# A change to a kernel

A Trainium2 kernel in raw Bass. Each change is traced through the code before it is run; then its result is given, and at the end why.

## The inputs

From the reference program:

~~~python
D_MODEL = 1024
BATCH = 1
SEQ = 512
DEPTH = 1
N_META = 16
HEAD_DIM = 64
SB_HEADS = D_MODEL // (2 * HEAD_DIM)
RW_HEADS = D_MODEL // (2 * HEAD_DIM)
SB_WIDTH = SB_HEADS * HEAD_DIM
RW_WIDTH = RW_HEADS * HEAD_DIM
DECAY_LORA = 64
AAA_LORA = 64
GATE_LORA = 128
RW_SHIFT_WIDTH = 3 * RW_WIDTH + DECAY_LORA + AAA_LORA + GATE_LORA
P_IN = 3 * SB_WIDTH + RW_SHIFT_WIDTH + 2 * D_MODEL
D_FF = -(-8 * D_MODEL // (3 * 256)) * 256
Q_BLOCK = 128
RMS_EPS = 1e-6
GN_EPS = 64e-5
kernel_name = 'hybrid_stickbreak_rwkv7_block'
_drawn_inputs = setup_inputs
def setup_inputs(seed: int = 0) -> dict:
    key = jax.random.key(seed)
    ks = jax.random.split(key, 26)
    nrm = lambda k, shape, s: jax.random.normal(k, shape, jnp.float32) * s
    L = DEPTH
    return {
        'x': nrm(ks[0], (BATCH, SEQ, D_MODEL), 1.0),
        'meta_tokens': nrm(ks[1], (N_META, D_MODEL), 1.0),
        'norm_mix_pre': 1.0 + nrm(ks[2], (L, D_MODEL), 0.05),
        'norm_mix_post': 1.0 + nrm(ks[3], (L, D_MODEL), 0.05),
        'w_in': nrm(ks[4], (L, D_MODEL, P_IN), D_MODEL ** -0.5),
        'rw_shift_mu': jax.random.uniform(ks[5], (L, RW_SHIFT_WIDTH), jnp.float32),
        'rw_decay_up': nrm(ks[6], (L, DECAY_LORA, RW_WIDTH), 0.5 * DECAY_LORA ** -0.5),
        'rw_decay_base': jax.random.uniform(ks[7], (L, RW_WIDTH), jnp.float32, -6.0, -1.0),
        'rw_aaa_up': nrm(ks[8], (L, AAA_LORA, RW_WIDTH), AAA_LORA ** -0.5),
        'rw_aaa_base': nrm(ks[9], (L, RW_WIDTH), 0.1),
        'rw_gate_up': nrm(ks[10], (L, GATE_LORA, RW_WIDTH), GATE_LORA ** -0.5),
        'rw_k_k': 0.85 + nrm(ks[11], (L, RW_WIDTH), 0.1),
        'rw_k_a': 1.0 + nrm(ks[12], (L, RW_WIDTH), 0.1),
        'rw_r_k': nrm(ks[13], (L, RW_HEADS, HEAD_DIM), 0.1),
        'rw_ln_gain': 1.0 + nrm(ks[14], (L, RW_WIDTH), 0.05),
        'rw_ln_bias': nrm(ks[15], (L, RW_WIDTH), 0.02),
        'w_branch_sb': nrm(ks[16], (L, SB_WIDTH, D_MODEL), SB_WIDTH ** -0.5),
        'w_branch_rw': nrm(ks[17], (L, RW_WIDTH, D_MODEL), RW_WIDTH ** -0.5),
        'w_out': nrm(ks[18], (L, D_MODEL, D_MODEL), D_MODEL ** -0.5),
        'norm_ffn_pre': 1.0 + nrm(ks[19], (L, D_MODEL), 0.05),
        'norm_ffn_post': 1.0 + nrm(ks[20], (L, D_MODEL), 0.05),
        'w_ffn_gate': nrm(ks[21], (L, D_MODEL, D_FF), D_MODEL ** -0.5),
        'w_ffn_up': nrm(ks[22], (L, D_MODEL, D_FF), D_MODEL ** -0.5),
        'w_ffn_down': nrm(ks[23], (L, D_FF, D_MODEL), D_FF ** -0.5),
    }
def setup_inputs(seed=0):
    import zlib
    import numpy as np
    out = dict(_drawn_inputs(seed))
    spreads = {}
    factors = {'rw_decay_up': 5.002, 'rw_aaa_base': 2.815, 'rw_ln_bias': 5.548}
    for name, (base, spread) in spreads.items():
        noise = np.random.default_rng([zlib.crc32(name.encode()), seed]).standard_normal(out[name].shape)
        drawn = base * np.exp(spread * noise) if base else spread * noise
        out[name] = __import__('jax').numpy.asarray(drawn.astype(out[name].dtype))
    for name, factor in factors.items():
        out[name] = (out[name] * factor).astype(out[name].dtype)
    return out
~~~

## The kernel

This version passes the check below. Parts that the changes do not touch are left out, as marked.

~~~python
from contextlib import ExitStack
import concourse.bass as bass
from concourse import mybir
F32 = mybir.dt.float32
F32R = mybir.dt.float32r
U8 = mybir.dt.uint8
ALU = mybir.AluOpType
ACT = mybir.ActivationFunctionType
P = 128
D = 1024
SEQ = 512
META = 16
T = META + SEQ
# ... lines 14 to 17 left out
C = 64
# ... lines 19 to 24 left out
QB = SEQ // P
# ... lines 26 to 34 left out
K_ID, K_TRI, K_CTRI, K_TM, K_BLK, K_LT, K_LE, K_IST, K_CEN, K_RST = 0, 128, 256, 384, 512, 640, 704, 768, 832, 896
NK = K_RST + T
NB = LEVELS * C
RAW = 4
SPL = 2
BLOCKS = (4, 0, 1, 2, 3)
# ... lines 41 to 52 left out
U_FFN = U_OUT + KT
# ... lines 54 to 56 left out
assert U_FFN % SPL == 0 and 2 * FT % RAW == 0 and RAW % SPL == 0
# ... lines 58 to 62 left out
POST_ITEMS = {"lb": ([], [], [], ["lb0", "lb1", "lb2", "lb3"]),
# ... lines 64 to 68 left out
              "out": ([], [], ["out0", "out1"], []), "round": ([], ["hi0", "hi1"], [], ["lo0", "lo1"])}
# ... lines 70 to 82 left out
def tail_steps(lists):
    return [f"{s}{t - i}" for t in range(QB + len(lists) - 1) for i, steps in enumerate(lists)
            if 0 <= t - i < QB for s in steps]
# ... lines 86 to 90 left out
TAIL_FFN = ["silu", "act", "hi", "lo"]
# ... lines 92 to 95 left out
def after(steps, n, step):
    return n * len(steps) + steps.index(step) + 1
LAST_C = NC_ - 1
FIRST_LEVELS = META.bit_length() - 1
KINDS = {"i": "inv", "s": "seq", "a": "att", "h": "sum", "m": "meta", "g": "gate", "u": "unit"}
def order(text):
    return [(KINDS[t[0]], int(t[1:t.index(".")]), t[t.index(".") + 1:]) for t in text.split()]
def signals(steps):
# ... lines 104 to 122 stand in the diff
h0.ln0 i0.xt2 i0.w3 h0.w1 g1.hi a1.z2 h1.exp1 i0.xt3 i0.w4 a1.z1 h1.ln1 h0.w0 i0.xt4 i0.w5 h1.exp0 h1.ln0 g2.hi
a1.z0 s0.sa h1.w1 i1.w1 i1.xt0 h2.exp1 h2.ln1 g3.hi h1.w0 i1.w2 i1.xt1 h2.exp0 h2.ln0 s1.kh s1.bh a0.wm i1.xt2
i1.w3 h2.w1 g4.hi s1.z i1.w4 s1.sa i1.xt3 h3.exp1 h3.ln1 a0.o s1.out i1.w5 i1.xt4 h2.w0 h3.exp0 s2.kh s2.bh
a2.z2 h3.ln0 s2.z i2.xt0 s2.sa i2.w1 a2.z1 h3.w1 s2.out i2.w2 i2.xt1 h4.exp1 h3.w0 h4.ln1 i2.w3 s3.bh s3.kh
i2.xt2 a2.z0 m1.exp h4.exp0 s3.z a1.wm h4.ln0 s3.sa m1.ln i2.w4 i2.xt3 s3.out g5.hi a1.o h4.w1 i2.xt4 i2.w5
h5.exp1 s4.bh s4.kh a3.z2 h5.ln1 s4.z h4.w0 s4.sa a3.z1 i3.xt0 i3.w1 s4.out h5.exp0 h5.ln0 i3.xt1 i3.w2 a3.z0
s5.kh s5.bh h5.w1 g6.hi s5.z h6.exp1 i3.xt2 s5.sa i3.w3 h6.ln1 h5.w0 s5.out h6.exp0 i3.w4 i3.xt3 a2.wm h6.ln0
g7.hi s6.kh s6.bh i3.xt4 i3.w5 h6.w1 s6.z s6.sa i4.xt0 i4.w1 h7.exp1 s6.out h6.w0 h7.ln1 i4.w2 i4.xt1 h7.exp0
g8.hi s7.kh s7.bh h7.ln0 s7.z i4.xt2 i4.w3 s7.sa h7.w1 g9.hi s7.out i4.xt3 i4.w4 h7.w0 a3.wm a2.o i4.xt4 i4.w5
s8.z a3.o s8.sa s8.out
# ... lines 133 to 151 stand in the diff
a2.m2 a2.m3 a2.m1 s3.bh s3.kh a2.m0 s4.bh s4.kh i3.ident a3.m3 a3.m2 a3.m1 s5.kh s5.bh a3.m0 s6.bh s6.kh
i4.ident s7.kh s7.bh
""")
MIX_PE, MIX_ACT, MIX_DVE, MIX_POOL = (signals(t) for t in (ORDER_PE, ORDER_ACT, ORDER_DVE, ORDER_POOL))
def upto(steps, kind, n, step):
    return steps.index((kind, n, step)) + 1
def last_of(steps, kind, n, names):
    return max(upto(steps, kind, n, t) for t in names)
def build(nc, x, meta, w_in, w_sb, w_rw, w_out, w_g, w_u, w_d, decay_up, aaa_up, gate_up,
          vecs, g_mix_pre, g_mix_post, g_ffn_pre, g_ffn_post, kf, kb, out):
    with ExitStack() as ctx:
        def sem(name):
            return ctx.enter_context(nc.semaphore(name))
        base = (nc.sbuf_base + 31) // 32 * 32
        end = nc.sbuf_usable_end
        cursor = [base]
        def sb(name, shape, dt=F32):
            size = 1
            for n in shape[1:]:
                size *= n
            size *= 1 if dt == U8 else 4
            t = nc.alloc_sbuf_tensor_at(name, shape, dt, offset=cursor[0])
            cursor[0] += (size + 31) // 32 * 32
            assert cursor[0] <= end, (name, cursor[0], end)
            return t
        raw = [sb(f"w_raw{i}", [P, 1024]) for i in range(RAW)]
# ... lines 178 to 181 left out
        consts_at = cursor[0]
        consts = sb("consts", [P, NK])
        bytes_ = sb("byte_masks", [P, NB], U8)
        vcol = sb("vec_cols", [P, NVEC + 4])
        small = sb("small", [P, 32])
        gup = sb("gate_up_w", [P, 512])
        ident = consts[:, K_ID:K_ID + P]
        blk = consts[:, K_BLK:K_BLK + P]
        st_lt = consts[:, K_LT:K_LT + C]
        st_id = consts[:, K_IST:K_IST + C]
        st_le = consts[:, K_LE:K_LE + C]
        reset = consts[:, K_RST:K_RST + T]
        fixed_end = cursor[0]
        cursor[0] = consts_at + 4 * K_TRI
# ... lines 196 to 201 stand in the diff
        ffn_at = cursor[0]
        cursor[0] = ffn_at - 2 * KT * T * 4
        held_hi = [sb(f"wd_hi{i}", [P, 1024], F32R) for i in range(HELD - SPL)]
        held_lo = [sb(f"wd_lo{i}", [P, 1024], F32R) for i in range(HELD - SPL)]
        assert cursor[0] <= ffn_at
        cursor[0] = ffn_at
        qT = sb("qT", [P, PAIRS, SEQ])
        kv_at = cursor[0]
        kT = sb("kT", [P, PAIRS, T])
        vtok_at = cursor[0]
        vtok = sb("v_tok", [P, QB, 512])
        vmeta = sb("v_meta", [P, 2, HD])
        ar = sb("a_r", [P, 2, PAIRS, TP])
        bk_at = cursor[0]
# ... lines 216 to 220 left out
        bonus_at = cursor[0]
        bonus = sb("bonus", [P, PAIRS, SEQ])
        mix_at = cursor[0]
# ... lines 224 to 229 left out
        norm_end = cursor[0]
        cursor[0] = mix_at
# ... lines 232 to 250 left out
        cursor[0] = max(cursor[0], norm_end)
# ... lines 252 to 255 left out
        cursor[0] = ffn_at
# ... lines 257 to 260 left out
        cursor[0] = vtok_at
        ksq_hi = sb("k_sq_hi", [P, T], F32R)
        cursor[0] = prep_end
        cursor[0] = bonus_at
# ... lines 265 to 268 left out
        aab, xx, ww = (batch(n) for n in ("aab", "x_inv", "w_inv"))
        gate_raw = [sb("gate_raw0", [P, SEQ])]
        xt = [batch(f"xt{i}") for i in range(2)]
        arb, aak, ark, bh, kh, v_tm, z_st, sa_st, s_st = (
            st(n) for n in ("arb", "aak", "ark", "bh", "kh", "v_tm", "z_st", "sa_st", "s_st"))
        NS = 1280
# ... lines 275 to 279 left out
        cursor[0] = sp_at
        sp_lo = sb("softplus_lo", [P, NS], F32R)
        spm_lo = sb("meta_softplus_lo", [P, SEQ], F32R)
        sp_hi = sb("softplus_hi", [P, NS], F32R)
        spm_hi = sb("meta_softplus_hi", [P, SEQ], F32R)
        gate_raw.append(sb("gate_raw1", [P, SEQ]))
        cursor[0] = mix_at
# ... lines 287 to 290 left out
        cursor[0] = kv_at
        osb_hi = sb("osb_hi", [P, PAIRS, SEQ], F32R)
        osb_lo = sb("osb_lo", [P, PAIRS, SEQ], F32R)
        cursor[0] = bk_at
        orw_hi = sb("orw_hi", [P, PAIRS, SEQ], F32R)
        orw_lo = sb("orw_lo", [P, PAIRS, SEQ], F32R)
        cursor[0] = mix_at
# ... lines 298 to 320 left out
        psum = ctx.enter_context(nc.psum_tensor("psum", [P, 8, 512], F32))
# ... lines 322 to 327 left out
        def sides(b, c0, m, n=C, n0=0, n1=C):
# ... lines 329 to 369 left out
        tri_ok = sem("tri_ok")
        mix_zero = sem("mix_zero")
        mix_pe, mix_act, mix_dve, mix_pool = (sem(f"mix_{e}") for e in ("pe", "act", "dve", "pool"))
# ... lines 373 to 438 left out
        def lo_unit(dve, u):
            dve.wait_ge(w_hi_done, u + 1)
            hi, lo = split(u)
            nc.vector.tensor_sub(lo[:], raw[u % RAW][:], hi[:].bitcast(F32)).then_inc(w_split, 1)
        def products(u, w0, outs, xh, xl, kts, last=False):
            hi, lo = w_hi[u % SPL], w_lo[u % SPL]
# ... lines 445 to 453 left out
        WIDTH = [SEQ - P * j for j in range(QB)]
        OFF = [sum(WIDTH[:j]) for j in range(QB + 1)]
        PART = (slice(0, OFF[2]), slice(OFF[2], NS))
        SPAN = {0: slice(0, OFF[1]), 1: slice(OFF[1], OFF[2]), 2: slice(OFF[2], NS)}
        IB, SB_ = 0, 2
        CBANK, QBANKS, GBANK = 4, (5, 6), 7
# ... lines 460 to 626 left out
        def _(act):
# ... lines 628 to 646 left out
            def block_hi(i):
                c0, width = norm_cols(BLOCKS[i])
# ... lines 649 to 669 left out
            s_.activation(vcol[:, 0:NVEC], psum[:, 7, 0:NVEC], ACT.Copy).then_inc(vec_ok, 1)
            hi_unit(act, 2)
            n_shift = 0
            for u, (kind, f, p) in enumerate(ORDER):
# ... lines 674 to 726 left out
                if 19 <= u < 23:
# ... lines 728 to 731 left out
                    s_.activation(vmeta[two, o // 2, :], psum[two, 5, 0:HD], ACT.Copy).then_inc(v_out, 1)
            act.wait_ge(mix_zero, N_ZERO)
            for kind, n, s in ORDER_ACT:
                c = h = n
                if kind == "inv":
                    m = 2 * len(BATCHES[n])
                    j = int(s[-1])
                    if s[0] == "w":
                        act.wait_ge(mix_pe, last_of(MIX_PE, "inv", n, (f"W{j}", f"R{j - 1}")))
                        s_.activation(ww[:, :, 0:m, :], sides(IB, 0, m), ACT.Copy).then_inc(mix_act, 1)
                    else:
                        act.wait_ge(mix_pe, last_of(MIX_PE, "inv", n, (f"W{j + 1}", f"R{j}")))
                        s_.activation(xt[n % 2][:, :, 0:m, :], sides(IB, 256, m), ACT.Copy).then_inc(mix_act, 1)
                if kind == "seq":
                    if s in ("bh", "kh"):
                        act.wait_ge(mix_pe, last_of(MIX_PE, "seq", c, ("T0", "T1", "T2")))
                        dst, c0 = {"bh": (bh, 0), "kh": (kh, 128)}[s]
                        s_.activation(by_side(dst[:]), sides(SB_, c0, 2), ACT.Copy).then_inc(mix_act, 1)
                    if s == "z":
                        act.wait_ge(mix_pe, upto(MIX_PE, "seq", c, "Z"))
                        s_.activation(by_side(z_st[:]), sides(SB_, 0, 2), ACT.Copy).then_inc(mix_act, 1)
                    if s == "sa":
                        act.wait_ge(mix_pe, upto(MIX_PE, "seq", c, "SA"))
                        s_.activation(by_side(sa_st[:]), sides(SB_, 0, 2), ACT.Copy).then_inc(mix_act, 1)
                    if s == "out":
                        act.wait_ge(mix_pe, last_of(MIX_PE, "seq", c, ("OUT",) if c == LAST_C else ("OUT", "S")))
# ... lines 758 to 760 left out
                if kind == "meta":
# ... lines 762 to 764 left out
                    if s == "exp":
                        act.wait_ge(mix_dve, upto(MIX_DVE, "meta", n, "min"))
# ... lines 767 to 769 left out
                        s_.activation(spm_[:], spm_[:], ACT.Ln, bias=1.0).then_inc(mix_act, 1)
                if kind == "sum":
                    z_h = zs[h // 2 % 2][:, h % 2, :]
                    if s[:3] == "exp":
                        act.wait_ge(mix_dve, upto(MIX_DVE, "sum", h, f"min{s[3]}"))
                        part = sp_[:, PART[int(s[3])]]
                        s_.activation(part, part, ACT.Exp).then_inc(mix_act, 1)
                    if s[:2] == "ln":
                        act.wait_ge(mix_act, upto(MIX_ACT, "sum", h, f"exp{s[2]}"))
# ... lines 779 to 785 stand in the diff
                        act.wait_ge(mix_dve, last_of(MIX_DVE, "sum", h, ("s0", "s1")))
                        w = z_h[:, PART[0]]
                        s_.activation(w, w, ACT.Exp).then_inc(mix_act, 1)
                if kind == "att":
                    if s[0] == "z":
                        j = int(s[1])
                        act.wait_ge(mix_pe, upto(MIX_PE, "att", n, f"Q{j}"))
                        d = zs[n % 2][:, :, SPAN[j]]
                        s_.activation(d, psum[:, QBANKS[0]:QBANKS[0] + 2, 0:d.shape[2]], ACT.Copy).then_inc(mix_act, 1)
                    if s == "wm":
                        for h in (2 * n, 2 * n + 1):
                            act.wait_ge(mix_dve, upto(MIX_DVE, "sum", h, "s4"))
                        w = zm[n // 2][64 * (n % 2):64 * (n % 2) + 64, :]
                        s_.activation(w, w, ACT.Exp).then_inc(mix_act, 1)
                    if s == "o":
                        act.wait_ge(mix_pe, upto(MIX_PE, "att", n, "O"))
# ... lines 802 to 888 left out
            with act.Fori(0, N_FFN_LOOP) as i:
                for s in range(RAW):
                    u0 = U_FFN + s
                    if s % 2 == 0:
                        t = s // 2
                        act.wait_ge(w_used, i * RAW + (u0 + 1))
# ... lines 895 to 897 left out
                    act.wait_ge(w_used, i * RAW + (u0 + 2))
                    act.wait_ge(w_in_raw[v % RAW], i * 16 + landed(v))
                    s_.activation(w_hi[v % SPL][:], raw[v % RAW][:], ACT.Copy).then_inc(w_hi_done, 1)
            for k in range(3, FT):
                hi_unit(act, U_DOWN + k)
            for t, b in enumerate(DOWN_ORDER):
                for h, part in enumerate("ab"):
                    act.wait_ge(blocks_done, QB - 1 + 2 * t + h + 1)
# ... lines 906 to 912 left out
        def _(dve):
            v_ = nc.vector
            def norm_lo(n, width, c0, b=None):
                b = 4 + n % 4 if b is None else b
                for h in range(2):
                    dve.wait_ge(n_hi, n + h + 1)
                    v_.tensor_sub(h_lo[:, 4 * h:4 * h + 4, c0:c0 + width], quads(b + h, width),
                                  h_hi[:, 4 * h:4 * h + 4, c0:c0 + width].bitcast(F32)).then_inc(n_lo, 1)
            def mean(i):
                b = BLOCKS[i]
                dve.wait_ge(n_sq, i + 1)
                v_.tensor_scalar(small[:, 8 + b:9 + b], small[:, b:b + 1], 1.0 / D, RMS_EPS,
                                 ALU.mult, ALU.add).then_inc(n_dve, 1)
# ... lines 926 to 937 left out
            def block_lo(i):
                c0, width = norm_cols(BLOCKS[i])
# ... lines 940 to 959 left out
            v_.tensor_scalar(vcol[:, NVEC:NVEC + PAIRS], vcol[:, V_KA:V_KA + PAIRS], -1.0, 1.0,
                             ALU.mult, ALU.add).then_inc(vec_ok, 1)
# ... lines 962 to 966 left out
            for u, (kind, f, p) in enumerate(ORDER):
                if kind in ("xwa", "xg", "r", "k", "v"):
# ... lines 969 to 979 left out
                    v_.scalar_tensor_tensor(dst, diff[:], vcol[:, mu:mu + 1], st[:, 1:T + 1],
                                            ALU.mult, ALU.add).then_inc(shifted, 1)
# ... lines 982 to 985 left out
                if q - 1 in range(PAIRS) and step == 0:
                    dve.wait_ge(bonus_pe, q)
                    m = HALF - META
                    v_.tensor_mul(bonus[:, q - 1, 0:m], psum[:, 6, META:HALF], vv[:, q - 1, C:C + m])
                    v_.tensor_mul(bonus[:, q - 1, m:SEQ], psum[:, 7, 0:HALF], vv[:, q - 1, C + m:TP]).then_inc(bonus_dve, 1)
# ... lines 991 to 995 left out
                if q in range(PAIRS) and step == 1:
# ... lines 997 to 1002 left out
                    v_.tensor_tensor_scan(csum[:], reset, sig_w[:], 0.0, ALU.mult, ALU.add).then_inc(prep_dve, 1)
# ... lines 1004 to 1006 left out
                if q in range(PAIRS) and step == 2:
# ... lines 1008 to 1011 left out
                    v_.tensor_scalar(kmod[:], a_gate[:], vcol[:, V_KA + q:V_KA + q + 1],
                                     vcol[:, NVEC + q:NVEC + q + 1], ALU.mult, ALU.add).then_inc(prep_dve, 1)
                    dve.wait_ge(prep_dve, after(PREP_DVE, q, "k_a"))
                    v_.tensor_mul(kmod[:], kmod[:], kp[q % 2][:]).then_inc(prep_dve, 1)
                    dve.wait_ge(prep_dve, after(PREP_DVE, q, "kmod"))
                    v_.scalar_tensor_tensor(rkp[:], rp[q % 2][:], vcol[:, V_RK + q:V_RK + q + 1], kmod[:],
                                            ALU.mult, ALU.mult).then_inc(prep_dve, 1)
                    dve.wait_ge(prep_dve, after(PREP_DVE, q, "rk"))
                    v_.tensor_copy(rk_hi[:], rkp[:]).then_inc(prep_dve, 1)
                if q in range(PAIRS) and step == 3:
                    dve.wait_ge(prep_act, after(PREP_ACT, q, "exc"))
                    v_.tensor_mul(ar[:, 0, q, PAD:TP], kkn[:], p_exc[:]).then_inc(prep_dve, 1)
# ... lines 1024 to 1029 stand in the diff
                return ap.unsqueeze(1).unsqueeze(1).to_broadcast([P, 2, m, ap.shape[1]])
            for kind, n, s in ORDER_DVE:
                c = h = n
                if kind == "inv":
                    m = 2 * len(BATCHES[n])
                    if s in ("x0", "aab"):
                        dve.wait_ge(mix_pe, last_of(MIX_PE, "inv", n, ("A", "L")))
                    if s == "aab":
                        v_.tensor_tensor(aab[:, :, 0:m, :], sides(IB, 0, m), sides_of(st_lt, m), ALU.mult).then_inc(mix_dve, 1)
# ... lines 1039 to 1047 left out
                if kind == "seq":
                    if s in ("aak", "ark", "arb"):
                        dve.wait_ge(mix_pe, last_of(MIX_PE, "seq", c, ("F", "RB") if c else ("F",)))
                    if s == "aak":
                        v_.tensor_tensor(by_side(aak[:]), sides(SB_, 0, 2, P), sides_of(st_lt, 2), ALU.mult).then_inc(mix_dve, 1)
                    if s == "ark":
                        v_.tensor_tensor(by_side(ark[:]), sides(SB_, 0, 2, P, C, P), sides_of(st_le, 2), ALU.mult).then_inc(mix_dve, 1)
                    if s == "arb":
                        v_.tensor_tensor(by_side(arb[:]), sides(SB_, 256, 2), sides_of(st_le, 2), ALU.mult).then_inc(mix_dve, 1)
                    if s == "v":
                        dve.wait_ge(mix_pe, upto(MIX_PE, "seq", c, "T2"))
                        if c != LAST_C:
                            dve.wait_ge(mix_act, last_of(MIX_ACT, "seq", c, ("bh", "kh")))
                        v_.tensor_copy(by_side(v_tm[:]), sides(SB_, 256, 2)).then_inc(mix_dve, 1)
                    if s == "decay":
                        dve.wait_ge(mix_pe, upto(MIX_PE, "seq", c, "SA"))
                        pcb = pc[:, :, c:c + 1].to_broadcast([P, PAIRS, C])
                        v_.tensor_tensor(z_st[:], s_st[:], pcb, ALU.mult).then_inc(mix_dve, 1)
                    if s == "s":
                        if c:
                            dve.wait_ge(mix_act, upto(MIX_ACT, "seq", c, "out"))
                        else:
                            dve.wait_ge(mix_pe, upto(MIX_PE, "seq", c, "S"))
                        dve.wait_ge(mix_dve, upto(MIX_DVE, "seq", c, "decay"))
                        v_.tensor_tensor(by_side(s_st[:]), sides(SB_, 128, 2), by_side(z_st[:]), ALU.add).then_inc(mix_dve, 1)
                if kind == "gate":
                    if s == "raw":
# ... lines 1075 to 1080 left out
                if kind == "meta":
                    if s == "min":
                        dve.wait_ge(mix_act, upto(MIX_ACT, "meta", n, "z"))
                        if n:
                            dve.wait_ge(mix_pe, upto(MIX_PE, "sum", 4 * n - 1, "C4"))
# ... lines 1086 to 1089 left out
                    if s == "hi":
                        dve.wait_ge(mix_dve, upto(MIX_DVE, "meta", n, "max"))
                        v_.tensor_copy(spm_hi[:], spm_[:]).then_inc(mix_dve, 1)
                    if s == "lo":
                        dve.wait_ge(mix_dve, upto(MIX_DVE, "meta", n, "hi"))
                        v_.tensor_sub(spm_lo[:], spm_[:], spm_hi[:].bitcast(F32)).then_inc(mix_dve, 1)
                if kind == "sum":
                    p = h // 2
                    z_h = zs[p % 2][:, h % 2, :]
                    if s == "min1":
                        dve.wait_ge(mix_act, upto(MIX_ACT, "att", p, "z2"))
                        dve.wait_ge(mix_pool, last_of(MIX_POOL, "att", p, ("m2", "m3")))
                        if h:
                            dve.wait_ge(mix_pe, upto(MIX_PE, "sum", h - 1, "C1"))
                        v_.tensor_scalar(sp_[:, PART[1]], z_h[:, PART[1]], BIG_Z, None, ALU.min).then_inc(mix_dve, 1)
                    if s == "min0":
                        dve.wait_ge(mix_act, last_of(MIX_ACT, "att", p, ("z0", "z1")))
                        dve.wait_ge(mix_pool, last_of(MIX_POOL, "att", p, ("m0", "m1")))
                        if h:
                            dve.wait_ge(mix_pe, upto(MIX_PE, "sum", h - 1, "C4"))
                        v_.tensor_scalar(sp_[:, PART[0]], z_h[:, PART[0]], BIG_Z, None, ALU.min).then_inc(mix_dve, 1)
                    if s[:3] == "max":
                        part = PART[int(s[3])]
                        dve.wait_ge(mix_act, upto(MIX_ACT, "sum", h, f"ln{s[3]}"))
                        v_.tensor_tensor(sp_[:, part], sp_[:, part], z_h[:, part], ALU.max).then_inc(mix_dve, 1)
                    if s[:2] == "hi":
                        part = PART[int(s[2])]
                        dve.wait_ge(mix_dve, upto(MIX_DVE, "sum", h, f"max{s[2]}"))
                        v_.tensor_copy(sp_hi[:, part], sp_[:, part]).then_inc(mix_dve, 1)
                    if s[:2] == "lo":
                        part = PART[int(s[2])]
                        dve.wait_ge(mix_dve, upto(MIX_DVE, "sum", h, f"hi{s[2]}"))
                        v_.tensor_sub(sp_lo[:, part], sp_[:, part], sp_hi[:, part].bitcast(F32)).then_inc(mix_dve, 1)
# ... lines 1123 to 1129 stand in the diff
                            d = zm[h // 4][meta_rows(h), :]
                            v_.tensor_tensor(d, d, psum[meta_rows(h), CBANK, :], ALU.subtract).then_inc(mix_dve, 1)
            for kind, i in LATE:
                if kind in ("recip0", "recip1"):
                    q = int(kind[5])
                    dve.wait_ge(post_act, upto(POST_ACT, "post", i, f"root{q}"))
                    y = yrs[2 * i + q][:]
                    v_.reciprocal(y, y).then_inc(post_dve, 1)
# ... lines 1138 to 1148 left out
                if kind == "out":
                    for q in range(2):
                        dve.wait_ge(post_dve, upto(POST_DVE, "post", i, f"add{q}"))
                        dve.wait_ge(post_pe, upto(POST_PE, "post", i, f"gate{q}"))
                        if i:
                            dve.wait_ge(post_pool, upto(POST_POOL, "post", i - 1, f"lo{q}"))
# ... lines 1155 to 1180 left out
            def out_gain(n):
# ... lines 1182 to 1188 left out
                v_.tensor_scalar(small[:, 12 + b:13 + b], small[:, b:b + 1], 1.0 / D, RMS_EPS,
                                 ALU.mult, ALU.add).then_inc(tail_dve, 1)
                v_.tensor_mul(ztok[b][:, 0:512], bank(OUT_BANKS[b]), grows[:, 0, 0:512]).then_inc(tail_dve, 1)
            def out_norm(n):
# ... lines 1193 to 1195 left out
                v_.scalar_tensor_tensor(resid[:, b, :], ztok[b][:], small[:, 24 + b:25 + b], resid[:, b, :],
                                        ALU.mult, ALU.add).then_inc(tail_dve, 1)
# ... lines 1198 to 1209 left out
            dve.wait_ge(resid_in, 16 * QB)
# ... lines 1211 to 1226 left out
            with dve.Fori(0, N_FFN_LOOP) as i:
                per = 2 * len(TAIL_FFN)
                for s in range(RAW):
                    u0 = U_FFN + s
                    v = u0 + 2
                    dve.wait_ge(w_hi_done, i * RAW + (v + 1))
                    v_.tensor_sub(w_lo[v % SPL][:], raw[v % RAW][:], w_hi[v % SPL][:].bitcast(F32)).then_inc(w_split, 1)
                    if s % 2 == 1:
# ... lines 1235 to 1245 left out
                        v_.tensor_tensor(act_lo[:, bass.ds(tile, 1), :], ffn_u[t][:].unsqueeze(1),
                                         act_hi[:, bass.ds(tile, 1), :].bitcast(F32),
                                         ALU.subtract).then_inc(tail_dve, 1)
            for k in range(2, FT):
                lo_unit(dve, U_DOWN + k)
            for t, b in enumerate(DOWN_ORDER):
                for h, part in enumerate("ab"):
                    c = slice(512 * h, 512 * h + 512)
                    dve.wait_ge(tail_act, len(TAIL_1_ACT) + TAIL_2_ACT.index(f"sq_{part}{t}") + 1)
# ... lines 1255 to 1265 left out
        def _(pe):
            t_ = nc.tensor
# ... lines 1268 to 1276 left out
            def unit_part(u, ks, o, c0, c1):
                hi, lo = split(u)
# ... lines 1279 to 1383 left out
            def heads(bnk, c0, n, moved, terms, opened=0, apart=None):
                rest = terms[opened:]
# ... lines 1386 to 1396 left out
            def quarter(bnk, c0, turned, moved, k0, w, m):
                for q in range(2):
                    for p in (q, 2 + q):
                        for hd in range(2):
                            k = rows(p, hd, turned).start + k0
                            o = rows(p, hd, moved).start + C // 2 - k0
                            x0 = c0 + p % 2 * C + k0
# ... lines 1404 to 1418 left out
            def gate_piece(u, j):
                hi, lo = split(u)
# ... lines 1421 to 1429 left out
            for kind, n, s in ORDER_PE:
                c = h = n
                if kind == "gate":
                    j = int(s[1])
                    if j == 0:
                        pe.wait_ge(w_split, U_MIX + n + 1)
                        if n:
                            pe.wait_ge(mix_dve, upto(MIX_DVE, "gate", n - 1, "raw"))
# ... lines 1438 to 1440 left out
                if kind == "unit":
                    pe.wait_ge(w_split, U_MIX + EARLY + 1)
                    pe.wait_ge(mix_dve, upto(MIX_DVE, "inv", len(BATCHES) - 1, f"x{LAST}"))
                    products(U_MIX + EARLY, 0, [(bank(0), (META, T))], h_hi, h_lo, range(KT)).then_inc(w_used, 1)
                if kind == "inv":
                    chunks = BATCHES[n]
                    x_t = xt[n % 2]
                    if s == "A":
                        if n:
                            pe.wait_ge(mix_dve, upto(MIX_DVE, "inv", n - 1, f"x{LAST}"))
# ... lines 1451 to 1455 left out
                    if s[0] in "WR":
                        j = int(s[1]) - (s[0] == "W")
                        pe.wait_ge(mix_dve, last_of(MIX_DVE, "inv", n, ("aab", "x0") if j == 0 else (f"x{j}",)))
# ... lines 1459 to 1465 left out
                    if s[0] == "Y":
                        j = int(s[1])
                        pe.wait_ge(mix_act, last_of(MIX_ACT, "inv", n, (f"w{j}", f"xt{j - 1}")))
# ... lines 1469 to 1476 left out
                if kind == "seq":
                    if s == "F":
# ... lines 1479 to 1482 left out
                        else:
                            if c > 1:
                                pe.wait_ge(mix_act, upto(MIX_ACT, "seq", c - 1, "out"))
                            pe.wait_ge(mix_dve, upto(MIX_DVE, "seq", c - 1, "s"))
# ... lines 1487 to 1489 left out
                    if s in ("T0", "T1", "T2"):
                        pe.wait_ge(mix_dve, last_of(MIX_DVE, "seq", c, ("aak", "ark", "arb") if c else ("aak",)))
                        if c != LAST_C:
                            pe.wait_ge(mix_pool, last_of(MIX_POOL, "seq", c, ("bh", "kh")))
                        t = (bt, kt, vv)[int(s[1])]
                        mm = heads(SB_, 128 * int(s[1]), C, 1,
                                   [(0, lambda k, p: t[k, p, cols(c)], centring if s == "T2" else identity)])
                    if s == "Z1":
                        pe.wait_ge(mix_dve, upto(MIX_DVE, "seq", c, "v"))
                        mm = opening(SB_, 0, C, 0, (0, a_c, whole(s_st)))
                    if s == "Z":
                        fresh = (1, whole(aak), whole(v_tm))
                        if c:
                            pe.wait_ge(mix_pe, upto(MIX_PE, "seq", c, "Z1"))
                            mm = heads(SB_, 0, C, 0, [(0, a_c, whole(s_st)), fresh], opened=1)
                        else:
                            pe.wait_ge(mix_dve, upto(MIX_DVE, "seq", c, "v"))
                            mm = heads(SB_, 0, C, 0, [fresh])
                    if s == "SA":
                        b, e = divmod(c, 2)
                        pe.wait_ge(mix_act, upto(MIX_ACT, "seq", c, "z"))
                        pe.wait_ge(mix_dve, upto(MIX_DVE, "inv", b, f"x{LAST}"))
                        mm = heads(SB_, 0, C, 1, [(0, of_batch(xt[b % 2], e), whole(z_st))])
                    if s == "OUT1":
                        pe.wait_ge(mix_act, upto(MIX_ACT, "seq", c, "sa"))
                        mm = opening(SB_, 0, C, 0, (0, whole(s_st), r_c))
                    if s == "OUT":
                        fresh = [(1, whole(v_tm), whole(ark)), (1, whole(sa_st), whole(arb))]
                        pe.wait_ge(mix_pe, upto(MIX_PE, "seq", c, "OUT1"))
                        mm = heads(SB_, 0, C, 0, [(0, whole(s_st), r_c)] + fresh, opened=1)
                    if s == "S":
# ... lines 1521 to 1524 left out
                if kind == "meta":
# ... lines 1526 to 1528 left out
                    for q in range(2):
                        mm = t_.matmul(psum[64 * q:64 * q + 64, QBANKS[0], :], km[:, 2 * n + q, :], qT[:, 2 * n + q, :],
                                       start=True, stop=True)
                    mm.then_inc(mix_pe, 1)
                if kind == "att" and s[0] == "Q":
# ... lines 1534 to 1538 left out
                            pe.wait_ge(mix_act, upto(MIX_ACT, "att", n - 2, "o"))
                    else:
                        pe.wait_ge(mix_act, upto(MIX_ACT, "att", n, f"z{j + 1}"))
                    for t in ((0,), (1,), (2, 3))[j]:
                        k0, c0 = META + P * t, OFF[t] - OFF[j]
                        for hr in range(2):
                            mm = t_.matmul(psum[:, QBANKS[hr], c0:c0 + WIDTH[t]], kT[head(hr), n, k0:k0 + P],
                                           qT[head(hr), n, SEQ - WIDTH[t]:SEQ], start=(t == j), stop=True,
                                           skip_group_check=True)
# ... lines 1548 to 1579 stand in the diff
                    pe.wait_ge(mix_act, last_of(MIX_ACT, "sum", 2 * n + 1, ("w1", "w0")))
                    pe.wait_ge(mix_act, upto(MIX_ACT, "att", n, "wm"))
                    if n + 1 < PAIRS:
                        pe.wait_ge(mix_act, upto(MIX_ACT, "att", n + 1, "z0"))
                    else:
                        pe.wait_ge(mix_act, upto(MIX_ACT, "att", n - 1, "o"))
                    for hr in range(2):
                        m = meta_rows(2 * n + hr)
                        t_.matmul(psum[head(hr), QBANKS[1], :], vmeta[m, n // 2, :], zm[n // 2][m, :],
                                  start=True, stop=False)
                    for j in range(QB):
                        for hr in range(2):
                            v0 = (2 * n + hr) * HD
                            mm = t_.matmul(psum[head(hr), QBANKS[1], SEQ - WIDTH[j]:SEQ], vtok[:, j, v0:v0 + HD],
                                           zs[n % 2][:, hr, OFF[j]:OFF[j] + WIDTH[j]], start=False, stop=(j == QB - 1))
                    mm.then_inc(mix_pe, 1)
            for kind, i in LATE:
                if kind == "osb":
                    pe.wait_ge(mix_act, len(MIX_ACT))
                    pe.wait_ge(mix_dve, len(MIX_DVE))
                if kind == "var":
                    for q in range(2):
# ... lines 1602 to 1604 left out
                        t_.matmul(bank(6 + q), blk, ysq[q][:], start=True, stop=True).then_inc(post_pe, 1)
                if kind == "gates":
                    for q in range(2):
                        f0 = (2 * i + q) * P
                        t_.matmul(bank(2 + 2 * i + q), gup[:, f0:f0 + P], sg[:, META:T], start=True, stop=True).then_inc(post_pe, 1)
# ... lines 1610 to 1666 left out
            def ffn_part(s, ks, c0, c1):
                hi, lo = split(U_FFN + s)
# ... lines 1669 to 1756 left out
~~~

## The check

Each version is built for the chip and then run in the instruction-level simulator with its race detector on. The run must end, and the outputs must be finite and agree with the reference within bounds. A version can fail by a data race, a semaphore race, a deadlock, NaN or inf, wrong values, a read of memory that it has not written, or a refusal by the build. The simulator fills memory that was never written with NaN and refuses most reads of bytes that still belong to an earlier tile.

## Change 1, to the kernel above

~~~diff
--- before.py
+++ after.py
@@ -104,19 +104,19 @@
     return [t for t in steps if t[0] not in ("gate", "unit") or t[2] == "raw"]
 ORDER_PE = order("""
 m0.Q i0.A i0.L s0.F a0.Q2 g0.G0 s0.T1 i0.W1 i0.R0 s0.T0 s0.T2 a0.Q1 g0.G1 i0.Y1 a0.Q0 i0.W2 i0.R1 s0.Z m1.Q
-i0.Y2 h0.C3 g1.G0 i0.W3 i0.R2 h0.C2 g1.G1 i0.Y3 a1.Q2 h0.C1 i0.W4 i0.R3 a1.Q1 h0.C0 i0.Y4 g2.G0 i0.W5 i0.R4
-h0.C4 g2.G1 h1.C3 i0.Y5 a1.Q0 i1.A s0.SA i1.L h1.C2 g3.G0 i1.W1 i1.R0 s0.S h1.C1 g3.G1 h1.C0 i1.Y1 s1.F s1.RB
-h1.C4 i1.W2 i1.R1 g4.G0 i1.Y2 s1.T0 h2.C3 s1.T1 s1.T2 i1.W3 i1.R2 h2.C2 g4.G1 s1.Z1 i1.Y3 s1.Z h2.C1 i1.W4 i1.R3
-s1.SA a0.O s1.OUT1 i1.Y4 s1.OUT s1.S h2.C0 i1.W5 i1.R4 s2.F s2.RB h2.C4 i1.Y5 a2.Q2 s2.T0 s2.T1 s2.T2 i2.A i2.L
-h3.C3 g5.G0 s2.Z1 s2.Z i2.W1 i2.R0 s2.SA h3.C2 a2.Q1 s2.OUT1 i2.Y1 s2.OUT s2.S h3.C1 i2.W2 i2.R1 h3.C0 s3.F
-i2.Y2 s3.RB h3.C4 i2.W3 i2.R2 s3.T1 s3.T0 s3.T2 a2.Q0 g5.G1 s3.Z1 s3.Z i2.Y3 h4.C3 g6.G0 s3.SA i2.W4 i2.R3
-s3.OUT1 s3.OUT s3.S h4.C2 i2.Y4 a1.O s4.F s4.RB i2.W5 i2.R4 h4.C1 a3.Q2 s4.T1 s4.T0 s4.T2 i2.Y5 h4.C0 i3.A s4.Z1
-s4.Z i3.L h4.C4 s4.SA a3.Q1 i3.W1 i3.R0 s4.OUT1 s4.OUT s4.S h5.C3 i3.Y1 h5.C2 s5.F s5.RB i3.W2 i3.R1 a3.Q0 s5.T1
-s5.T0 s5.T2 i3.Y2 g6.G1 h5.C1 s5.Z1 s5.Z i3.W3 i3.R2 s5.SA h5.C0 g7.G0 i3.Y3 s5.OUT1 s5.OUT s5.S h5.C4 i3.W4
-i3.R3 s6.F s6.RB h6.C3 g7.G1 i3.Y4 s6.T1 h6.C2 s6.T0 s6.T2 i3.W5 i3.R4 g8.G0 s6.Z1 i3.Y5 s6.Z h6.C1 i4.A i4.L
-s6.SA h6.C0 i4.W1 i4.R0 s6.OUT1 s6.OUT s6.S i4.Y1 h6.C4 i4.W2 s7.F s7.RB i4.R1 g8.G1 s7.T0 s7.T1 s7.T2 i4.Y2
-h7.C3 g9.G0 s7.Z1 s7.Z i4.W3 i4.R2 h7.C2 s7.SA g9.G1 h7.C1 i4.Y3 s7.OUT1 s7.OUT s7.S i4.W4 i4.R3 h7.C0 s8.F
-s8.RB i4.Y4 h7.C4 a2.O s8.T2 i4.W5 i4.R4 s8.Z1 s8.Z i4.Y5 a3.O s8.SA u0.U s8.OUT1 s8.OUT
+i0.Y2 g1.G0 i0.W3 i0.R2 h0.C2 g1.G1 i0.Y3 a1.Q2 h0.C1 i0.W4 i0.R3 a1.Q1 h0.C0 i0.Y4 g2.G0 i0.W5 i0.R4 h0.C4
+g2.G1 i0.Y5 a1.Q0 i1.A s0.SA i1.L h1.C2 g3.G0 i1.W1 i1.R0 s0.S h1.C1 g3.G1 h1.C0 i1.Y1 s1.F s1.RB h1.C4 i1.W2
+i1.R1 g4.G0 i1.Y2 s1.T0 s1.T1 s1.T2 i1.W3 i1.R2 h2.C2 g4.G1 s1.Z1 i1.Y3 s1.Z h2.C1 i1.W4 i1.R3 s1.SA a0.O
+s1.OUT1 i1.Y4 s1.OUT s1.S h2.C0 i1.W5 i1.R4 s2.F s2.RB h2.C4 i1.Y5 a2.Q2 s2.T0 s2.T1 s2.T2 i2.A i2.L g5.G0 s2.Z1
+s2.Z i2.W1 i2.R0 s2.SA h3.C2 a2.Q1 s2.OUT1 i2.Y1 s2.OUT s2.S h3.C1 i2.W2 i2.R1 h3.C0 s3.F i2.Y2 s3.RB h3.C4
+i2.W3 i2.R2 s3.T1 s3.T0 s3.T2 a2.Q0 g5.G1 s3.Z1 s3.Z i2.Y3 g6.G0 s3.SA i2.W4 i2.R3 s3.OUT1 s3.OUT s3.S h4.C2
+i2.Y4 a1.O s4.F s4.RB i2.W5 i2.R4 h4.C1 a3.Q2 s4.T1 s4.T0 s4.T2 i2.Y5 h4.C0 i3.A s4.Z1 s4.Z i3.L h4.C4 s4.SA
+a3.Q1 i3.W1 i3.R0 s4.OUT1 s4.OUT s4.S i3.Y1 h5.C2 s5.F s5.RB i3.W2 i3.R1 a3.Q0 s5.T1 s5.T0 s5.T2 i3.Y2 g6.G1
+h5.C1 s5.Z1 s5.Z i3.W3 i3.R2 s5.SA h5.C0 g7.G0 i3.Y3 s5.OUT1 s5.OUT s5.S h5.C4 i3.W4 i3.R3 s6.F s6.RB g7.G1
+i3.Y4 s6.T1 h6.C2 s6.T0 s6.T2 i3.W5 i3.R4 g8.G0 s6.Z1 i3.Y5 s6.Z h6.C1 i4.A i4.L s6.SA h6.C0 i4.W1 i4.R0 s6.OUT1
+s6.OUT s6.S i4.Y1 h6.C4 i4.W2 s7.F s7.RB i4.R1 g8.G1 s7.T0 s7.T1 s7.T2 i4.Y2 g9.G0 s7.Z1 s7.Z i4.W3 i4.R2 h7.C2
+s7.SA g9.G1 h7.C1 i4.Y3 s7.OUT1 s7.OUT s7.S i4.W4 i4.R3 h7.C0 s8.F s8.RB i4.Y4 h7.C4 a2.O s8.T2 i4.W5 i4.R4
+s8.Z1 s8.Z i4.Y5 a3.O s8.SA u0.U s8.OUT1 s8.OUT
 """)
 ORDER_ACT = order("""
 m0.z m0.exp a0.z2 m0.ln h0.exp1 i0.w1 i0.xt0 a0.z1 s0.bh s0.kh h0.ln1 a0.z0 i0.xt1 s0.z i0.w2 g0.hi m1.z h0.exp0
@@ -133,19 +133,18 @@
 """)
 ORDER_DVE = order("""
 m0.min i0.aab s0.aak i0.x0 h0.min1 m0.max m0.hi m0.lo g0.raw i0.x1 s0.v h0.max1 h0.hi1 h0.lo1 h0.min0 i0.x2
-h0.s3 g0.lo h0.s2 h0.max0 h0.hi0 h0.lo0 i0.x3 g1.raw h1.min1 h0.s1 g1.lo h0.s0 i0.x4 h1.max1 h1.hi1 h1.lo1
-h1.min0 h0.s4 h1.s3 i0.x5 g2.raw h1.max0 h1.hi0 i1.x0 i1.aab s0.decay h1.s2 h1.lo0 g2.lo s0.s h1.s1 h2.min1
-g3.raw h1.s0 i1.x1 s1.ark s1.arb h2.min0 h1.s4 s1.aak h2.max1 h2.hi1 h2.lo1 g3.lo i1.x2 h2.s3 h2.max0 s1.v h2.s2
-h2.hi0 h2.lo0 g4.raw i1.x3 g4.lo h2.s1 s1.decay h3.min1 h3.max1 h3.hi1 i1.x4 h3.lo1 s1.s h2.s0 s2.aak s2.arb
-s2.ark h3.min0 i1.x5 h2.s4 s2.v i2.aab i2.x0 h3.s3 h3.max0 h3.hi0 s2.decay h3.s2 h3.lo0 i2.x1 h3.s1 s2.s h4.min1
-h3.s0 i2.x2 s3.arb s3.ark s3.aak h3.s4 m1.min h4.max1 h4.hi1 s3.v h4.lo1 h4.min0 g5.raw i2.x3 h4.s3 s3.decay
-h4.max0 h4.hi0 m1.max s3.s i2.x4 h4.lo0 m1.hi m1.lo h4.s2 g5.lo s4.ark s4.aak s4.arb h5.min1 h4.s1 i2.x5 s4.v
-h4.s0 i3.aab i3.x0 s4.decay h5.max1 h5.hi1 h4.s4 h5.lo1 h5.min0 h5.s3 s4.s i3.x1 h5.s2 s5.aak s5.arb s5.ark
-h5.max0 h5.hi0 i3.x2 h5.lo0 s5.v g6.raw h5.s1 h6.min1 g6.lo s5.decay h5.s0 h6.max1 h6.hi1 h6.lo1 i3.x3 s5.s
-h6.min0 h5.s4 s6.ark s6.aak h6.s3 s6.arb g7.raw i3.x4 h6.s2 h6.max0 g7.lo s6.v h6.hi0 h6.lo0 i3.x5 h6.s1 i4.x0
-i4.aab s6.decay h6.s0 h7.min1 i4.x1 s6.s h7.min0 h6.s4 s7.ark s7.aak s7.arb h7.max1 h7.hi1 h7.lo1 g8.raw i4.x2
-h7.s3 g8.lo s7.v h7.max0 h7.s2 s7.decay h7.hi0 h7.lo0 g9.raw h7.s1 i4.x3 g9.lo s7.s h7.s0 s8.arb s8.ark i4.x4
-s8.aak h7.s4 s8.v i4.x5
+g0.lo h0.s2 h0.max0 h0.hi0 h0.lo0 i0.x3 g1.raw h1.min1 h0.s1 g1.lo h0.s0 i0.x4 h1.max1 h1.hi1 h1.lo1 h1.min0
+h0.s4 i0.x5 g2.raw h1.max0 h1.hi0 i1.x0 i1.aab s0.decay h1.s2 h1.lo0 g2.lo s0.s h1.s1 h2.min1 g3.raw h1.s0 i1.x1
+s1.ark s1.arb h2.min0 h1.s4 s1.aak h2.max1 h2.hi1 h2.lo1 g3.lo i1.x2 h2.max0 s1.v h2.s2 h2.hi0 h2.lo0 g4.raw
+i1.x3 g4.lo h2.s1 s1.decay h3.min1 h3.max1 h3.hi1 i1.x4 h3.lo1 s1.s h2.s0 s2.aak s2.arb s2.ark h3.min0 i1.x5
+h2.s4 s2.v i2.aab i2.x0 h3.max0 h3.hi0 s2.decay h3.s2 h3.lo0 i2.x1 h3.s1 s2.s h4.min1 h3.s0 i2.x2 s3.arb s3.ark
+s3.aak h3.s4 m1.min h4.max1 h4.hi1 s3.v h4.lo1 h4.min0 g5.raw i2.x3 s3.decay h4.max0 h4.hi0 m1.max s3.s i2.x4
+h4.lo0 m1.hi m1.lo h4.s2 g5.lo s4.ark s4.aak s4.arb h5.min1 h4.s1 i2.x5 s4.v h4.s0 i3.aab i3.x0 s4.decay h5.max1
+h5.hi1 h4.s4 h5.lo1 h5.min0 s4.s i3.x1 h5.s2 s5.aak s5.arb s5.ark h5.max0 h5.hi0 i3.x2 h5.lo0 s5.v g6.raw h5.s1
+h6.min1 g6.lo s5.decay h5.s0 h6.max1 h6.hi1 h6.lo1 i3.x3 s5.s h6.min0 h5.s4 s6.ark s6.aak s6.arb g7.raw i3.x4
+h6.s2 h6.max0 g7.lo s6.v h6.hi0 h6.lo0 i3.x5 h6.s1 i4.x0 i4.aab s6.decay h6.s0 h7.min1 i4.x1 s6.s h7.min0 h6.s4
+s7.ark s7.aak s7.arb h7.max1 h7.hi1 h7.lo1 g8.raw i4.x2 g8.lo s7.v h7.max0 h7.s2 s7.decay h7.hi0 h7.lo0 g9.raw
+h7.s1 i4.x3 g9.lo s7.s h7.s0 s8.arb s8.ark i4.x4 s8.aak h7.s4 s8.v i4.x5
 """)
 ORDER_POOL = order("""
 i0.ident s0.kh s0.bh a0.m3 a0.m2 a0.m1 a0.m0 a1.m2 a1.m3 a1.m1 i1.ident a1.m0 s1.kh s1.bh i2.ident s2.kh s2.bh
@@ -196,6 +195,8 @@
         tri_r = sb("tri_r", [P, 3 * P], F32R)
         cursor[0] = consts_at + 4 * K_RST
         km = sb("k_meta", [P, PAIRS, C])
+        all_r = sb("all_r", [P, P], F32R)
+        assert cursor[0] <= consts_at + 4 * NK
         cursor[0] = fixed_end
         h_hi = sb("h_hi", [P, KT, T], F32R)
         h_lo = sb("h_lo", [P, KT, T], F32R)
@@ -779,7 +780,7 @@
                         part = sp_[:, PART[int(s[2])]]
                         s_.activation(part, part, ACT.Ln, bias=1.0).then_inc(mix_act, 1)
                     if s == "w1":
-                        act.wait_ge(mix_dve, last_of(MIX_DVE, "sum", h, ("s2", "s3")))
+                        act.wait_ge(mix_dve, upto(MIX_DVE, "sum", h, "s2"))
                         w = z_h[:, PART[1]]
                         s_.activation(w, w, ACT.Exp).then_inc(mix_act, 1)
                     if s == "w0":
@@ -1024,6 +1025,9 @@
                     dve.wait_ge(prep_dve, after(PREP_DVE, q, "bneg"))
                     v_.tensor_mul(bt[:, q, PAD:TP], bneg[:], p_inv[:]).then_inc(prep_dve, 1)
             dve.wait_ge(mix_zero, N_ZERO)
+            v_.tensor_add(all_r[:], consts[:, K_TRI:K_TRI + P],
+                          consts[:, K_TRI + P:K_TRI + 2 * P]).then_inc(tri_ok, 1)
+            dve.wait_ge(tri_ok, 1)
             v_.tensor_copy(tri_r[:], consts[:, K_TRI:K_TRI + 3 * P]).then_inc(tri_ok, 1)
             dve.wait_ge(bonus_kept, 16)
             def sides_of(ap, m):
@@ -1123,7 +1127,10 @@
                     if s[0] == "s":
                         j = int(s[1])
                         dve.wait_ge(mix_pe, upto(MIX_PE, "sum", h, f"C{j}"))
-                        if j < QB:
+                        if j == 2:
+                            d = z_h[:, OFF[2]:NS]
+                            v_.tensor_tensor(d, d, psum[:, CBANK, 0:NS - OFF[2]], ALU.subtract).then_inc(mix_dve, 1)
+                        elif j < QB:
                             d = z_h[:, OFF[j]:OFF[j] + WIDTH[j]]
                             v_.tensor_tensor(d, d, psum[:, CBANK, SEQ - WIDTH[j]:SEQ], ALU.subtract).then_inc(mix_dve, 1)
                         else:
@@ -1548,32 +1555,41 @@
                     mm.then_inc(mix_pe, 1)
                 if kind == "sum":
                     j = int(s[1])
-                    if j in (3, 2):
+                    def add(c0, w, part, t, first=False, last=False):
+                        return t_.matmul(psum[:, CBANK, c0:c0 + WIDTH[t]], w, part[:, OFF[t]:OFF[t] + WIDTH[t]],
+                                         start=first, stop=last, skip_group_check=True)
+                    own, rest, every = tri_r[:, 0:P], tri_r[:, P:2 * P], all_r[:]
+                    if j == 2:
                         pe.wait_ge(mix_dve, last_of(MIX_DVE, "sum", h, ("hi1", "lo1")))
-                    else:
-                        pe.wait_ge(mix_dve, last_of(MIX_DVE, "sum", h, ("hi1", "lo1", "hi0", "lo0")))
-                    if j == 3:
                         if h:
                             pe.wait_ge(mix_dve, upto(MIX_DVE, "sum", h - 1, "s4"))
                         else:
-                            pe.wait_ge(tri_ok, 1)
+                            pe.wait_ge(tri_ok, 2)
+                        for part in (sp_hi, sp_lo):
+                            add(0, own, part, 2, first=(part is sp_hi))
+                            add(P, every, part, 3)
+                            mm = add(WIDTH[2], own, part, 3)
                     else:
-                        i = 0 if j == 4 else j + 1
-                        pe.wait_ge(mix_dve, upto(MIX_DVE, "sum", h, f"s{i}"))
+                        pe.wait_ge(mix_dve, last_of(MIX_DVE, "sum", h, ("hi1", "lo1", "hi0", "lo0")))
+                    if j == 1:
+                        pe.wait_ge(mix_dve, upto(MIX_DVE, "sum", h, "s2"))
                         for part in (sp_hi, sp_lo):
-                            t_.matmul(psum[:, CBANK, SEQ - WIDTH[i]:SEQ], tri_r[:, P:2 * P],
-                                      part[:, OFF[i]:OFF[i] + WIDTH[i]], start=False, stop=False,
-                                      skip_group_check=True)
+                            add(P, own, part, 1, first=(part is sp_hi))
+                            add(2 * P, every, part, 2)
+                            mm = add(3 * P, every, part, 3)
+                    if j == 0:
+                        pe.wait_ge(mix_dve, upto(MIX_DVE, "sum", h, "s1"))
+                        for part in (sp_hi, sp_lo):
+                            add(P, rest, part, 1)
+                            mm = add(0, own, part, 0)
                     if j == 4:
+                        pe.wait_ge(mix_dve, upto(MIX_DVE, "sum", h, "s0"))
+                        for part in (sp_hi, sp_lo):
+                            add(0, rest, part, 0)
                         pe.wait_ge(mix_dve, last_of(MIX_DVE, "meta", h // 4, ("hi", "lo")))
                         for part in (spm_hi, spm_lo):
                             mm = t_.matmul(bank(CBANK), tri_r[:, 2 * P:3 * P], part[:], start=False, stop=(part is spm_lo),
                                            skip_group_check=True)
-                    else:
-                        for part in (sp_hi, sp_lo):
-                            mm = t_.matmul(psum[:, CBANK, SEQ - WIDTH[j]:SEQ], tri_r[:, 0:P],
-                                           part[:, OFF[j]:OFF[j] + WIDTH[j]], start=(j == 3 and part is sp_hi),
-                                           stop=False, skip_group_check=True)
                     mm.then_inc(mix_pe, 1)
                 if kind == "att" and s == "O":
                     pe.wait_ge(mix_act, last_of(MIX_ACT, "sum", 2 * n, ("w1", "w0")))
~~~

### Trace

1. The hunks in order.
- ORDER_PE: the `h*.C3` entries go, leaving C2, C1, C0, C4 per head. This moves the `mix_pe` counts.
- ORDER_DVE: the `h*.s3` entries go. This moves the `mix_dve` counts.
- Allocation: `all_r` [P, 128] F32R is placed after `km` in the K_RST bytes of `consts`.
- ACT `w1`: waits for `s2` alone.
- DVE setup: one `tensor_add` into `all_r`, one more increment of `tri_ok`, and a wait for 1.
- DVE `s2`: covers z columns OFF[2]:NS from bank 4 columns 0:384.
- PE `sum`: rewritten over `CBANK` (4), `tri_r`, `all_r`, `sp_hi`, `sp_lo`; waits on `tri_ok`, s4, s2, s1 and s0.

2. Orders. In the new PE text, heads 0 to 7 each list C2, C1, C0, C4 once; in the DVE text each lists s2, s1, s0, s4 once. The counts are computed from these lists, by `upto` or `len`, so a removal shifts producer and consumer together. The printed users of the removed names were the old `w1` wait and the old `C3` branch, and both are rewritten. The waits in the left-out lines (for example 1534 to 1538) cannot be checked for those names.

3. Allocation. PAIRS is 4 and C is 64, so `km` takes 4·64·4 = 1024 bytes. `all_r` takes 512. The K_RST area is T·4 = 528·4 = 2112 bytes, and 1536 fits, so the new assert holds. `cursor[0] = fixed_end` follows, so nothing later moves. Does `all_r` overwrite live data? Its bytes are the tail of `reset`, whose printed reader is `tensor_tensor_scan(csum[:], reset, ...)` on DVE. That scan increments `prep_dve`; by q = 3, step 3, DVE has waited for `after(PREP_DVE, q, "bneg")`, beyond step 1's scan. The write of `all_r` comes after that wait in the same stream, so the old read has finished. `km` occupies the first 1024 bytes and is disjoint.

4. Setup on DVE. `tri_r` lies at `consts_at + 4 * K_TRI`, the very bytes of K_TRI, K_CTRI and K_TM, so `tensor_copy(tri_r, ...)` rounds in place. The new add reads K_TRI and K_CTRI first and increments `tri_ok` to 1. Does the copy overtake that read? `dve.wait_ge(tri_ok, 1)` stands between them, and at that moment only the add can have incremented the semaphore, so no different increment meets the wait. The copy brings it to 2, and PE's first C2 waits `tri_ok, 2`, covering both writes. Two SBUF inputs at partition 0 with an F32R output have the form of the existing `tensor_sub` into `h_lo`. The contents were loaded long before, as the copy already relied on them.

5. Is `all_r` the right matrix? The old scheme applied `tri_r[:, 0:P]` to a block and later added `tri_r[:, P:2P]` for the same block in the same columns. Its net weight was own plus rest, which is exactly the sum in `all_r`. If the entries are 0 and 1 the F32R rounding is exact; the contents of `kf` are not printed, but linearity settles the shape of the computation.

6. C2 by hand. WIDTH = 512, 384, 256, 128; OFF = 0, 512, 896, 1152, 1280. For `sp_hi`: own on part 896:1152 into columns 0:256 with start; every on 1152:1280 into 128:256; own on 1152:1280 into 256:384. The start clears the whole bank's bits, as the Trainium skill's PSUM page states, so columns 256:384 find clear bits and overwrite. Then `sp_lo` adds with no start. Columns 0:256 hold block 2's queries 256..511, with block 3 added at queries 384..511; 256:384 hold block 3 alone. `s2` subtracts from z columns 896:1280, which is 384 wide, as is `0:NS - OFF[2]`. The layouts agree.

7. C1: own on 512:896 into 128:512 with start, every for block 2 into 256:512, every for block 3 into 384:512. All three are query aligned, and `s1` reads 128:512. Does the start destroy a sum still needed? C2's content is consumed by `s2`, and C1 waits for `s2`. Blocks 2 and 3 are re-added in full, so nothing is missing.

8. C0: rest on block 1 into 128:512 turns its own into every. Own on block 0 goes into 0:512. Are columns 0:128 stale, since C2 wrote them? C1's start cleared their bits and C1 wrote from 128 up, so the `sp_hi` matmul overwrites 0:128 and adds elsewhere; `sp_lo` then adds everywhere. The result is own 0 plus every 1, 2, 3. C4 adds rest on block 0 and the meta products over the full bank, as before. `mm` is bound in each branch: the last add in C2, C1 and C0, the meta matmul in C4.

9. Bank 4 exclusion. C2 of head h waits for s4 of h−1; C1 for s2, C0 for s1, C4 for s0. Each write follows the DVE read of the previous content, so no PE write meets a DVE read in this bank. Head 0 has no predecessor and waits for `tri_ok`, as C3 did.

10. Reuse of `sp_hi`/`sp_lo`. PART[1] is 896:1280, now read by C2 and C1; the `min1` of the next head waits for C1 of h−1, still the last reader. PART[0] is read by C1, C0 and C4, and `min0` waits for C4. For head 0, C1 waits for hi0 and lo0 in the else branch, before its reads of 512:896. Covered.

11. ACT `w1` takes z 896:1280. One `s2` now writes all 384 columns, so the single wait suffices. `s2`'s in-place write follows `max1`'s read through hi1, lo1 and C2.

12. Did neighbours lean on the deleted waits? Old C3 carried s4 of h−1 and hi1/lo1. PE entries formerly between C3 and C2: for h1, `i1.A` waits for `i0.x5`, which DVE lists after h0.s4; for h2, `s1.T1` waits for aak, after h1.s4; for h3, `s2.Z1` waits for `s2.v`, after h2.s4, and `g5.G0` waits for `g4.raw`; for h4, `g6.G0` waits for `g5.raw`; for h5, `i3.Y1` waits on ACT; for h6, `s6.T1` waits for its masks; for h7, `g9.G0` waits for `g8.raw`. DVE entries after each s3 (`g0.lo`, `i0.x5`, `h2.max0`, `s3.decay`, `s4.s`, `s6.arb`, `g8.lo`) touch buffers other than bank 4. Where printed, their waits are their own: `s3.decay` for SA, `s4.s` for `out`. The gate bodies and the x waits are left out.

13. Deadlock. The old C2 waited for s3, which followed C3 and so s4 of h−1. The new C2's direct wait for s4 is therefore an edge already implied, at a later or equal place. No listed step moved relative to another; only entries vanished. `tri_ok` 1 is met by the preceding DVE add. No cycle can arise.

14. Legality. `all_r` and `sp_*` are both F32R, output widths are at most 512, and every write stays in bank 4. The second start before any stop carries `skip_group_check=True`, as do all its siblings. `s2` has one PSUM input.

15. Forecast. No printed line yields a fault. The riskiest access is C0's overwrite of columns 0:128 after C2 left data there, closed by C1's `first=(part is sp_hi)` clearing the bank; next is the in-place rounding under `all_r`'s source, closed by `dve.wait_ge(tri_ok, 1)`. What remains is left-out text that might name C3 or s3. A pass is expected.

Verdict before the run: it passes the check (chance of passing: 90 in 100).

### Result

The version passed the check.

## Why change 1 passed

A near version read memory that it had not written, or went out of bounds:

~~~text
RuntimeError: Attempt to read data for sbuf tensor consts_57 (id: 14) accessed memory that's potentially conflicting with
  - all_r_63 (line 172, 
~~~

From that version to this one:

~~~diff
--- before.py
+++ after.py
@@ -194,7 +194,8 @@
         cursor[0] = consts_at + 4 * K_TRI
         tri_r = sb("tri_r", [P, 3 * P], F32R)
-        all_r = sb("all_r", [P, P], F32R)
         cursor[0] = consts_at + 4 * K_RST
         km = sb("k_meta", [P, PAIRS, C])
+        all_r = sb("all_r", [P, P], F32R)
+        assert cursor[0] <= consts_at + 4 * NK
         cursor[0] = fixed_end
         h_hi = sb("h_hi", [P, KT, T], F32R)
~~~

The place most easily broken is the home of `all_r`, which has to lie over bytes of `consts` that nobody needs again. The cursor is set to `consts_at + 4 * K_RST` for `km`, and `all_r` follows it. `km` takes 4·64 = 256 columns from 896, so `all_r` holds columns 1152 to 1279, inside `reset` (896 to 1423). The one printed reader of `reset` is the scan into `csum`. It stands earlier on the same engine, which waits on `prep_dve` for "bneg" before the `tensor_add` that fills `all_r`. The assert against `4 * NK` holds: 1536 of 2112 bytes.

The near version put `all_r` straight after `tri_r`. That starts at column 128 and is 384 wide, so `all_r` covered columns 512 to 639, which is exactly `K_BLK`. `blk` is still needed afterwards: the "var" step runs `t_.matmul(bank(6 + q), blk, ysq[q][:], ...)` in `LATE`. The message names a read of `consts` against `all_r`; that this `blk` read is the one is likely, since it prints no columns. The deciding rule, from the message and the code: a name may overlay `consts`, whose bytes are not written again under the old name, only where the old name is read no more.

Inside the setup, `dve.wait_ge(tri_ok, 1)` keeps the in-place copy to `tri_r` behind the add that reads the same columns.

On a chip. No chip run of this version is shown, and a pass in the simulator leaves that open.

The trace in hindsight. The forecast was right. Step 3 decided it, with step 4 for the setup order; it placed `all_r` and found the last reader of the bytes under it. Four statements are false. Step 3, "the tail of `reset`": `all_r` takes bytes 1024 to 1535 of 2112, and 576 follow. Step 2, "the old `w1` wait and the old `C3` branch": the old else branch also waited for s3, through `f"s{i}"` with i = 3 at C2; it is rewritten too. Step 12, "DVE entries after each s3": it lists seven for eight heads; head 3's `h3.max0` is missing, and it touches `sp_` and z, not bank 4. Step 4, "have the form of the existing `tensor_sub` into `h_lo`": the first input there is `quads(b + h, width)`, and `b = 4 + n % 4` reads as a PSUM bank number (the body of `quads` is left out), so it has only one SBUF input; the matching form is the `tensor_sub` into `sp_lo`. Steps 2 and 12 left doubts on left-out lines; the pass settles for the simulator that none breaks this version.

To carry over. When a new tile is laid over part of a constants tensor, turn its byte range into that tensor's named columns and find the last reader of each name covered. A gap beside another overlay may be a constant still in use.
